# A change to a kernel

A Trainium2 kernel in raw Bass. Each change is traced through the code before it is run; then its result is given, and at the end why.

## The inputs

From the reference program:

~~~python
D_MODEL = 2048
BATCH = 1
SEQ = 256
DEPTH = 1
HEAD_DIM = 128
GRID_W = 64
Q_BLOCK = 128
EPS = 1e-6
A_HEADS = D_MODEL // (2 * HEAD_DIM)
A_KV_HEADS = A_HEADS // 4
A_GROUP = A_HEADS // A_KV_HEADS
A_ROPE_THETA = 10000.0
AXIAL_DIM = HEAD_DIM // 2
B_VDIM = 2 * HEAD_DIM
B_HEADS = D_MODEL // (2 * B_VDIM)
PARTIAL_ROPE_DIM = HEAD_DIM // 4
PARTIAL_ROPE_THETA = 500000.0
A_Q = A_HEADS * HEAD_DIM
A_KV = A_KV_HEADS * HEAD_DIM
B_QK = B_HEADS * 2 * HEAD_DIM
B_V = B_HEADS * B_VDIM
D_IN = A_Q + 2 * A_KV + 2 * B_QK + B_V
D_MIX = A_Q + B_V
D_FF = 5632
DEPTH_2 = 2
CTX_LEN = 256
POOL_WIDTH = D_MODEL // 4
CONV_WIDTH = D_MODEL // 4
NA_WIDTH = D_MODEL - POOL_WIDTH - CONV_WIDTH
MIX_WIDTH = POOL_WIDTH + NA_WIDTH + CONV_WIDTH
POOL_WINDOWS = (2, 4, 8, 16)
POOL_GROUP = POOL_WIDTH // len(POOL_WINDOWS)
NA_HEAD_DIM = 64
NA_HEADS = NA_WIDTH // NA_HEAD_DIM
NA_KH = 8
NA_KW = 16
ROPE_THETA = 10000.0
CONV_K = 31
NORM_EPS = 1e-6
LN_EPS = 1e-5
OFF_A_V = 0
def setup_inputs(seed=0):
    out = dict(first_inputs(seed))
    for name, value in second_inputs(seed + 1).items():
        if name != "x":
            out[name + "_2"] = value
    return out
def setup_inputs(seed=0):
    import zlib
    import numpy as np
    out = dict(_drawn_inputs(seed))
    spreads = {}
    factors = {'ffn1_norm': 5.081,
     'mix_norm': 3.025,
     'a_q_norm': 8.0,
     'a_k_norm': 8.0,
     'b_q_norm': 4.934,
     'b_k_norm': 4.578,
     'b_subln': 5.887,
     'ffn2_norm': 8.0,
     'out_norm': 2.875,
     'ctx_2': 2.794,
     'b_mod_2': 8.0,
     'norm_g_2': 8.0,
     'pool_scale_2': 4.243,
     'na_rpb_2': 24.703,
     'conv_dw_b_2': 57.762,
     'conv_ln_g_2': 42.021,
     'conv_ln_b_2': 64.0,
     'conv_pw_b_2': 60.247,
     'final_norm_g_2': 21.201}
    for name, (base, spread) in spreads.items():
        noise = np.random.default_rng([zlib.crc32(name.encode()), seed]).standard_normal(out[name].shape)
        drawn = base * np.exp(spread * noise) if base else spread * noise
        out[name] = __import__('jax').numpy.asarray(drawn.astype(out[name].dtype))
    for name, factor in factors.items():
        out[name] = (out[name] * factor).astype(out[name].dtype)
    return out
~~~

## The kernel

This version passes the check below. Parts that the changes do not touch are left out, as marked.

~~~python
from contextlib import ExitStack
import numpy as np
import concourse.bass as bass
from concourse import mybir
F32 = mybir.dt.float32
F32R = mybir.dt.float32r
ACT = mybir.ActivationFunctionType
ALU = mybir.AluOpType
AX = mybir.AxisListType.X
P = 128
D = 2048
KT = D // P
L = 256
CH = 512
# ... lines 15 to 18 left out
HD = 128
# ... lines 20 to 23 left out
GRID = 64
RPB_R, RPB_C = 15, 31
# ... lines 26 to 34 left out
def rope_tables():
    t = np.arange(L, dtype=np.float32)
    rows, cols = np.floor(t / GRID).astype(np.float32), (t % GRID).astype(np.float32)
# ... lines 38 to 56 left out
def bias_rows(rpb):
    q, k = np.arange(GRID)[:, None], np.arange(GRID)[None, :]
    first = np.clip(q - 8, 0, GRID - 16)
    cols = np.clip(k - q + RPB_C // 2, 0, RPB_C - 1)
# ... lines 61 to 66 left out
        self.pieces, self.taken, self.groups, self.fulls, self.turns = pieces, taken, groups, fulls, turns
def build(nc, a, out, xs_dram):
    ctx = ExitStack()
    with ctx:
# ... lines 71 to 78 left out
        S = {n: ctx.enter_context(nc.semaphore(n)) for n in sem_names}
        base = (nc.sbuf_base + 63) // 64 * 64
        top = [base]
        def at(name, offset, shape, dt=F32):
# ... lines 83 to 89 left out
        Q = 96 * K1
# ... lines 91 to 120 left out
        tm2 = at("tm2", Q + 32 * K1, [P, 2, CH])
        tm3 = at("tm3", Q + 40 * K1, [P, CH])
        sdg = at("sdg", Q + 100 * K1, [P, 4, P])
        zst2 = at("zst2", Q + 64 * K1, [P, KT, 2 * L])
        sqj2 = at("sqj2", Q + 36 * K1, [P, 2, CH])
        qkvg = at("qkvg", Q, [P, 4, 4, 2 * CH])
        ca = at("ca", Q, [P, 5, 4, CH])
# ... lines 128 to 131 left out
        gatb = at("gatb", Q + 48 * K1, [P, 2, D])
# ... lines 133 to 178 left out
        mx = keep("mx", [P, 2, 2])
# ... lines 180 to 186 left out
        ones = keep("ones", [P, P])
# ... lines 188 to 191 left out
        acc = [ctx.enter_context(nc.psum_tensor(f"acc{i}", [P, CH], F32)) for i in range(4)]
        tp = [ctx.enter_context(nc.psum_tensor(f"tp{i}", [P, CH], F32)) for i in range(2)]
        cgw = ctx.enter_context(nc.psum_tensor("cgw", [P, 2, CH], F32))
        cg = [cgw[:, i, :] for i in range(2)]
        phases = {}
        total = [0, 0, 0, 0, 0]
        def phase(name, pieces, taken, groups, fulls=0, turns=None):
# ... lines 199 to 202 left out
        DK = FT
# ... lines 204 to 218 left out
        CA = ((10, 0), (11, 1), (0, 3), (1, 4), (12, 2))
        for ly in range(2):
# ... lines 221 to 232 left out
        TG = ((1, 0, 0, 0), (1, 1, 2, 1), (0, 0, 8, 0), (2, 0, 4, 1), (2, 1, 6, 0), (3, 0, 18, 1), (3, 1, 20, 0),
# ... lines 234 to 267 left out
        def kt_of(n):
            u, half = spot(n)
            return 2 * u + half
# ... lines 271 to 276 left out
        def o_bank(nt, k):
            return tp[k % 2][:] if nt == 4 else (tp[0], tp[1], acc[2], acc[3])[k % 4][:, 0:L]
        O_TURNED = (0, 1, 2, 3, 12, 13, 14, 15)
        def head_rows(nt, n):
            k = kt_of(n) - 4
            return qkvg[:, 3, 0:nt, k * P:(k + 1) * P]
        def tok_tiles(v):
            return v.rearrange("p (t n) -> p t n", n=P)
        def shared(p):
            m, r = divmod(p, 4)
            return m % 2, 4 * (m // 2) + r
        def x_kt(p):
            return p if p < 4 else p // 2 + 2 if p % 2 == 0 and p <= 26 else None
# ... lines 290 to 300 stand in the diff
        def hi_piece(act, g):
            u, half = spot(g)
# ... lines 303 to 310 left out
        def mm3(pe, bank, act_hi, act_lo, slot, start, stop):
            pe.matmul(bank, act_hi, hi[:, slot, :], start=start, stop=False)
            pe.matmul(bank, act_lo, hi[:, slot, :], start=False, stop=False)
            return pe.matmul(bank, act_hi, lo[:, slot, :], start=False, stop=stop)
        def o_lo(kt, cols):
            return oT_lo[kt // 8][:, kt % 8, cols]
        def chunk_pieces(pe, src, nt, p0, kts, bank, free, after=None, before=None, apart=False, between=None):
            def product(j, t):
                if j == 0:
                    free(t)
                kt = kt_of(j)
                last = mm3(pe, bank[t][:], src(0, kt, t), src(1, kt, t), (p0 + j) % RING, j == 0, j == kts - 1)
                if j == kts - 1 and t < nt - 1:
                    last.then_inc(S["acc_done"], 1)
                if t == nt - 1:
                    last.then_inc(S["pieces_used"], 1)
            joint = kts - RING if apart else kts
            for j in range(joint):
                if before:
                    before(j)
                pe.wait_ge(S["lo_made"], p0 + j + 1)
                for t in range(nt):
                    product(j, t)
                if after:
                    after(j)
            for t in range(nt if apart else 0):
                for j in range(joint, kts):
                    if t == 0:
                        pe.wait_ge(S["lo_made"], p0 + j + 1)
                    product(j, t)
                    if after and t == nt - 1:
                        after(j)
                if between:
                    between(t)
# ... lines 345 to 349 left out
        def bank_done(eng, ph, nt, c, t, kts=16):
# ... lines 351 to 395 left out
        def mod_load(eng, n):
            wait(eng, "mod_done", n - 1)
            ly, m = divmod(n, MODS)
            cols = slice(m // 2 * P, (m // 2 + 1) * P)
# ... lines 400 to 403 left out
        def _(sp):
            def unit(g, src):
                wait(sp, "lo_made", 4 * ((g - RING) // 2) + g % 2 + 3 if g >= RING else 0)
                sp.dma_start(raw[:, g % RING, :].rearrange("p (j n) -> p j n", j=2), src).then_inc(S[f"raw{g % RING}"], 16)
# ... lines 408 to 444 left out
            for ly in range(2):
# ... lines 446 to 453 left out
                for k, (c, _) in enumerate(CA):
                    if k == 2:
                        wait(sp, "acc_taken", phases[f"ca{ly}"].taken)
# ... lines 457 to 483 left out
        def _(act):
# ... lines 485 to 487 left out
            def row_consts():
                act.dma_start(brow[0:96, :], a["b_mod_2"].rearrange("l (k p) -> (l k) p", p=P)).then_inc(S["rows_in"], 16)
                for k, nm_ in enumerate(("conv_dw_b_2", "conv_ln_g_2", "conv_ln_b_2")):
                    act.dma_start(brow[96 + 8 * k:104 + 8 * k, :],
                                  a[nm_].rearrange("l (k p) -> (l k) p", p=P)).then_inc(S["rows_in"], 16)
# ... lines 493 to 513 left out
            def square(junk, src, dst):
                wait(act, "sq_made", squares[0])
                squares[0] += 1
                act.activation(junk, src, ACT.Square, accum_out=dst).then_inc(S["sq_made"], 1)
# ... lines 518 to 521 left out
            def z_take(dst, ly, who, c):
                act.wait_ge(S["mods_made"], 2 * ly + who + 1)
                for f in range(2):
                    turned[0] += 1
                    act.wait_ge(S["zt_done"], turned[0])
                    for k in range(2):
                        kt = 4 * c + 2 * f + k
                        ins = act.activation(dst[:, kt, who * L:(who + 1) * L], tp[f][:, k * L:(k + 1) * L], ACT.Copy,
                                             scale=mA[:, who, kt:kt + 1])
                    ins.then_inc(S["zt_taken"], 1)
# ... lines 532 to 535 left out
            def z_hi(ph, n, streams):
                kt = kt_of(n)
                act.wait_ge(S["tg_full"], ph.fulls + later(streams) + n + 1)
# ... lines 539 to 542 left out
            def gate_up(ph, ly, extra):
# ... lines 544 to 547 left out
                for c in range(FC):
# ... lines 549 to 555 left out
                    for t in range(2):
                        gate_done(act, ph, c, 0, t)
                        act.activation(ub[:, t], acc[t][:], ACT.Silu, scale=rs[:, t:t + 1]).then_inc(S["gate_act"], 1)
                return u_hi
            def stream(p0, chunks, kts=16, last=False, after=None):
                for c in range(chunks):
                    for j in range(LOOK, kts + (0 if last and c == chunks - 1 else LOOK)):
                        hi_piece(act, p0 + kts * c + j)
                        if after:
                            after(c, j)
# ... lines 566 to 628 left out
            def at1_side(s):
# ... lines 630 to 644 left out
                for g in now(T_AT, s - 5):
                    act.wait_ge(S["tq_done"], g + 1)
                    c0 = TG[g][2]
# ... lines 648 to 736 left out
            z_take(zst, 0, 0, 3)
# ... lines 738 to 747 left out
                       .then_inc(S["x4_in"], 1)
            def ca1_side(c, j):
                n = x_kt(16 * c + j)
# ... lines 751 to 765 stand in the diff
            for ly in range(2):
                nt = NT[ly]
                z_side = (ca0_side, ca1_side)[ly]
                def ca_side(c, j, ly=ly, nt=nt, z_side=z_side):
                    z_side(c, j)
                    ph = phases[f"ca{ly}"]
                    if c in (2, 4) and 5 <= j < 5 + nt:
                        act.wait_ge(S["acc_taken"], ph.taken + c * nt)
                        t = j - 5
                        if c == 2:
                            act.activation(ca[:, 1, t], ca[:, 1, t], ACT.Sigmoid).then_inc(S["sig_made"], 1)
                        else:
                            act.activation(ca[:, 4, t], ca[:, 4, t], ACT.Silu).then_inc(S["ag_made"], 1)
# ... lines 779 to 786 left out
                    if (c, j) in pool_places(ly)[1]:
                        g = pool_places(ly)[1].index((c, j))
                        act.wait_ge(S["pl_done"], 4 * ly + g + 1)
                        act.activation(pdT[:, g, 0:nt * P], cg[g % 2][:, 0:nt * P], ACT.Copy).then_inc(S["pl_taken"], 1)
# ... lines 791 to 793 left out
                def gate_c(c, j, ly=ly, nt=nt):
                    if c == 0 and 5 <= j < 5 + nt:
                        act.wait_ge(S["acc_taken"], phases[f"ca{ly}"].taken + 5 * nt)
                        act.activation(gC[:, j - 5], ca[:, 2, j - 5], ACT.Silu).then_inc(S["gc_made"], 1)
                for k, (nm_, _, n_, _) in enumerate(SEGS[ly]):
                    stream(phases[f"s{ly}{nm_}"].pieces, n_, after=gate_c if k == 0 else None)
                U = 6 if nt == 4 else 4
                u0, v0, kinds = units, units // 2, kinds_of(nt)
                act.wait_ge(S["acc_taken"], phases[f"mx{ly}"].taken)
                act.activation(qkvg[:, 3, 0:nt], qkvg[:, 3, 0:nt], ACT.Silu).then_inc(S["gates_made"], 1)
# ... lines 804 to 815 left out
                def take_k(p):
                    act.wait_ge(S["cg_done"], cgs + 2 * p + 2)
                    act.activation(Tk[p % 2][:], cg[1][:], ACT.Copy).then_inc(S["cg_taken"], 1)
                def na_exp(u):
# ... lines 820 to 824 left out
                    else:
                        for t in range(2):
                            cols = slice(t * L, (t + 1) * L)
# ... lines 828 to 864 left out
                def o2_side(c, j, ly=ly, nt=nt):
                    if c == 0 and j < 16:
                        o_hi(j)
                    for i in gate_at(nt, c, j - 6):
                        who, k = strip_of(nt, i)
                        act.wait_ge(S["gs_done"], 8 * ly + i + 1)
                        act.activation(gatb[:, who, k * CH:(k + 1) * CH], cg[i % 2][:], ACT.Copy).then_inc(S["gs_taken"], 1)
                    if c == 0:
                        return
                    for t in range(nt):
                        if j == 5 + 2 * (t // 2) + t % 2:
                            act.wait_ge(S["acc_taken"], phases[f"o2{ly}"].taken + nt * (c - 1) + t + 1)
                            square(sqj2[:, t % 2], x4[:, t, (c - 1) * CH:c * CH], ssp[:, t, c - 1:c])
                    if ly == 0 and j == 10:
                        z_take(zst2, 1, 0, c - 1)
                    if ly == 0 and j == 12:
                        z_take(zst2, 1, 1, c - 1)
                    if c == 3 and j == 14:
                        act.activation(zs[:, 5:6], ones[:, 0:1], ACT.Sqrt)
                    if ly == 0 and c == 3 and j == 15:
                        last_sums(ly, nt)
                        z_take(zst2, 1, 0, 3)
# ... lines 887 to 903 left out
        def _(dve):
# ... lines 905 to 907 left out
            def group_lo(g, dst, dst_hi, src):
                dve.wait_ge(S["tg_hi"], g + 1)
                dve.tensor_tensor(dst, src, dst_hi, ALU.subtract).then_inc(S["tg_lo"], 1)
# ... lines 911 to 946 left out
            def z_diag(a, n, at=0):
                dve.wait_ge(S["rs_made"], norms[0])
                dve.tensor_tensor(sdg[:, at:at + n], ident[:].unsqueeze(1).broadcast_to([P, n, P]),
                                  zs[:, a:a + n].unsqueeze(2).broadcast_to([P, n, P]), ALU.mult).then_inc(S["s_diag"], 1)
            def z_full(ph, src, n, streams):
                f0 = ph.fulls + later(streams)
                wait(dve, "tg_lo", ph.groups - ph.fulls + f0 + n - 1)
                cols = slice(streams[0] * L, (streams[-1] + 1) * L)
                dve.tensor_tensor(tm2[:, n % 2, cols], src[:, kt_of(n), cols], cg[0][:, cols], ALU.mult)\
                   .then_inc(S["tg_full"], 1)
            def z_lo(ph, n, streams):
                kt = kt_of(n)
                dve.wait_ge(S["tg_hi"], ph.groups + later(streams) + n + 1)
                for who in streams:
                    cols = slice(who * L, (who + 1) * L)
                    ins = dve.scalar_tensor_tensor(out=hT[1][:, kt, cols], in0=tm2[:, n % 2, cols],
                                                   scalar=mB[:, who, kt:kt + 1], in1=hT[0][:, kt, cols].bitcast(F32),
                                                   op0=ALU.add, op1=ALU.subtract)
                ins.then_inc(S["tg_lo"], 1)
            def mod_part(n):
                ly, m = divmod(n, MODS)
# ... lines 968 to 976 left out
            def gate_up(ph, gates, ly, extra):
                def u_lo(c, f):
                    cols = slice(4 * c + 2 * f, 4 * c + 2 * f + 2)
# ... lines 980 to 1001 left out
            def down_proj(ph, ly, after, apart=False):
                for c in range(4):
                    for j in range(LOOK, DK + (0 if apart and c == 3 else LOOK)):
                        lo_piece(dve, ph.pieces + DK * c + j)
                        m, odd = divmod(DK * c + j - 3, 2)
                        if not odd and m in D_MODS:
                            mod_part(MODS * ly + 6 * FC + D_MODS.index(m))
                        after(c, j)
                    for t in range(1 if apart and c == 3 else 0, 2):
                        down_take(ph, c, t)
            def both_chunks(ph, take, after):
                for p in range(LOOK, 32 + LOOK):
                    lo_piece(dve, ph.pieces + p)
                    c = 0 if p < 16 + LOOK else 1
                    after(c, p - 16 * c)
                    if p == 30:
                        dve.wait_ge(S["acc_done"], ph.done + 1)
                        take(0, 0)
# ... lines 1020 to 1028 stand in the diff
                        lo_piece(dve, ph.pieces + 16 * c + j)
                        if extra:
                            extra(c, j - LOOK)
                        if after:
                            after(c, j)
                    for t in range(nt):
                        bank_done(dve, ph, nt, c, t)
                        evac(c, t)
            dve.memset(ones[:], 1.0).then_inc(S["cols_taken"], 1)
# ... lines 1038 to 1040 left out
            dve.tensor_copy(vec[:], acc[0][:, 0:NV]).then_inc(S["cols_taken"], 1)
# ... lines 1042 to 1045 left out
            def rows_take():
                dve.wait_ge(S["cols_made"], 2)
                for dst, c0, c1 in ((bmod[:], 0, 96), (cvec[:], 96, 120), (dw[:, 0, 0:124], P, P + 124),
                                    (dw[:, 1, 0:124], 2 * P, 2 * P + 124)):
                    dve.tensor_copy(dst, tp[0][:, c0:c1]).then_inc(S["cols_taken"], 1)
# ... lines 1051 to 1128 left out
            def k_scaled(pos, t):
                nh, c0 = (2, 0) if pos == 0 else (4, 4 * pos - 2)
# ... lines 1131 to 1254 left out
            def x_add(c, t):
                xv = x1[:, t, c * CH:(c + 1) * CH]
                dve.tensor_tensor(xv, acc[2 * (c % 2) + t][:], xv, ALU.add).then_inc(S["acc_taken"], 1)
# ... lines 1258 to 1315 left out
            def z_first(ph, src, streams):
                z_full(ph, src, 0, streams)
                z_full(ph, src, 1, streams)
                z_lo(ph, 0, streams)
            def z_next(ph, src, j, streams):
                if j < 16:
                    z_full(ph, src, j, streams)
                if j <= 16:
                    z_lo(ph, j - 1, streams)
            z_first(phases["n40"], zst, (0, 1))
            def ca0_side(c, j):
                if c == 0:
                    if j == 9:
                        dve.wait_ge(S["x4_in"], 2)
# ... lines 1330 to 1339 stand in the diff
                    dve.tensor_tensor(tm3[:], acc[3][:], gatb[:, 1, 3 * CH:D], ALU.mult).then_inc(S["tmp_made"], 1)
                    dve.wait_ge(S["tmp_made"], 16)
                    xv = x4[:, 3, 3 * CH:D]
                    dve.tensor_tensor(xv, tm3[:], xv, ALU.add).then_inc(S["acc_taken"], 1)
                if p == 14:
                    z_sums(2, 4, 2)
                    dve.tensor_scalar(zv[:, 2:4], zv[:, 2:4], 1.0 / D, EPS, ALU.mult, ALU.add)\
# ... lines 1347 to 1367 stand in the diff
                    if c == 2 and 8 <= j < 8 + nt:
                        t = j - 8
                        dve.wait_ge(S["sig_made"], 4 * ly + t + 1)
                        dve.tensor_tensor(ca[:, 0, t], ca[:, 0, t], ca[:, 1, t], ALU.mult).then_inc(S["glu_made"], 1)
                    if c == 3 and j in (4, 5, 6, 7):
                        k = 4 * ly + j - 4
                        dve.tensor_scalar(cv[:, j - 4], ones[:, 0:1].broadcast_to([P, 2 * L]), cvec[:, k:k + 1], None,
                                          ALU.mult).then_inc(S["conv_step"], 1)
                    if c == 4 and j in ((9, 10, 14, 15) if ly == 0 else (14, 15)):
# ... lines 1377 to 1381 left out
                        link(dve.tensor_tensor(ya[:, t], cg[t % 2][:], psc[:], ALU.mult))
                        dve.tensor_tensor(ya[:, t], ya[:, t], ca[:, 4, t], ALU.mult).then_inc(S["py_taken"], 1)
# ... lines 1384 to 1407 left out
                for nm_, c0, n_, snt in SEGS[ly]:
                    def tap(i, s, c0=c0):
                        j = i + c0
                        dve.wait_ge(S["conv_step"], j * 16 + (132 * ly + s + 1))
                        c, kk = s % 4, s // 4
                        yv = yT[:, c, 0:ns_, bass.ds(j * 4 + kk, L)]
# ... lines 1414 to 1421 stand in the diff
                    link(dve.bn_stats(bn[:, t], acc[t][:]))
                for t in range(nt):
# ... lines 1424 to 1428 left out
                U = 6 if nt == 4 else 4
                u0, v0, kinds = units, units // 2, kinds_of(nt)
                dve.wait_ge(S["acc_taken"], phases[f"mx{ly}"].taken)
                cg0 = 12 + 16 * ly
                G = U // 2
                def take_q(p):
                    dve.wait_ge(S["cg_done"], cg0 + 2 * p + 1)
                    dve.tensor_scalar(Tq[p % 2][:, 0:nt * P], cg[0][:, 0:nt * P], NA_D ** -0.5, None,
                                      ALU.mult).then_inc(S["cg_taken"], 1)
                def na_max(u):
# ... lines 1439 to 1451 left out
                    else:
                        for k in range(2):
                            cols = slice(k * L, (k + 1) * L)
# ... lines 1455 to 1467 left out
                def na_out(g):
                    t = kinds[2 * g % U][1]
                    n = 2 if t == 2 else 1
                    cols = slice(g % 2 * L, g % 2 * L + n * P)
                    block = qkvg[:, 3, t:t + n, g // G * P:(g // G + 1) * P]
                    dve.wait_ge(S["gt_done"], v0 + g + 1)
                    dve.tensor_copy(block, tok_tiles(acc[3][:, cols])).then_inc(S["gt_taken"], 1)
                    dve.wait_ge(S["o_done"], 12 + v0 + g + 1)
                    dve.wait_ge(S["gt_taken"], v0 + g + 1)
                    dve.tensor_tensor(block, tok_tiles(acc[2][:, cols]), block, ALU.mult).then_inc(S["o_taken"], 1)
# ... lines 1478 to 1487 left out
                def conv_gate(t):
# ... lines 1489 to 1494 left out
                    for k in range(2):
                        cols = slice(k * L, (k + 1) * L)
                        ins = dve.tensor_tensor(r2[k], tp[t % 2][:, cols], cpb[:, cols], ALU.add)
                    link(ins)
                    for k in range(2):
                        cols = slice(k * L, (k + 1) * L)
# ... lines 1501 to 1520 left out
                def o_low(n, ly=ly, nt=nt):
                    dve.wait_ge(S["tg_hi"], phases[f"mx{ly}"].groups + n + 1)
                    high, low = (h[:, kt_of(n), 0:nt * P] for h in hT)
# ... lines 1524 to 1531 left out
                def add_gated(i, t, ly=ly, nt=nt):
                    cols = bass.ds(i * CH, CH)
                    if t == 0:
                        if i == 0:
# ... lines 1536 to 1542 stand in the diff
                    xv = x4[:, t, cols]
                    dve.tensor_tensor(xv, tm2[:, t % 2], xv, ALU.add).then_inc(S["acc_taken"], 1)
                def o2_side(c, j, ly=ly, nt=nt):
                    if c == 0 and j < 16:
                        o_low(j)
                    for i in gate_at(nt, c, j):
                        who, k = strip_of(nt, i)
                        wait(dve, "gs_done", 8 * ly + i - 1)
                        if i == 0:
                            dve.wait_ge(S["tp_done"], phases[f"mx{ly}"].turns + 4)
                        dve.tensor_tensor(dg[:, i % 2].rearrange("p (k n) -> p k n", n=P),
                                          ident[:].unsqueeze(1).broadcast_to([P, 4, P]),
                                          mG[:, ly, who, 4 * k:4 * k + 4].unsqueeze(2).broadcast_to([P, 4, P]),
                                          ALU.mult).then_inc(S["gate_diag"], 1)
                    if ly == 0:
                        if c == 0 and j in (6, 9):
                            modulation(1, (6, 9).index(j))
                        if c == 3 and j == 15:
                            for t in range(2):
                                bank_done(dve, phases["o20"], 4, 3, t)
                                add_gated(3, t)
                            z_sums(0, 2, 14)
                            dve.tensor_scalar(zv[:, 0:2], zv[:, 0:2], 1.0 / D, EPS, ALU.mult, ALU.add)\
                               .then_inc(S["var_made"], 1)
                            z_reciprocal(0, 2)
                            z_diag(0, 2)
                            bank_done(dve, phases["o20"], 4, 3, 2)
                            add_gated(3, 2)
                    elif c and j in (9, 10):
                        dve.wait_ge(S["fin_in"], 16)
                        w_tile(x4, fgain[:, (c - 1) * CH:c * CH], j - 9, c - 1)
# ... lines 1574 to 1576 left out
                stream(phases[f"o2{ly}"], 4, nt, add_but_last, last=ly == 1, after=o2_side)
                if ly:
                    break
# ... lines 1580 to 1585 stand in the diff
            dve.tensor_scalar(zv[:, 0:2], zv[:, 0:2], 1.0 / D, EPS, ALU.mult, ALU.add).then_inc(S["var_made"], 1)
            z_reciprocal(0, 2)
            dve.wait_ge(S["rs_made"], norms[0])
# ... lines 1589 to 1591 left out
        def _(pe):
            def fill(bank, n):
                for _ in range(n):
                    pe.matmul(bank[:, 0:2 * P], ones[:], dw[:].rearrange("p a n -> p (a n)"), start=True, stop=True)
            z_turned = [0]
            def z_turn(src, t0, d0):
                for f in range(2):
                    z_turned[0] += 1
                    wait(pe, "zt_taken", z_turned[0] - 2)
                    for k in range(2):
                        for t in range(2):
                            cols = slice(d0 + (2 * f + k) * P, d0 + (2 * f + k + 1) * P)
                            ins = pe.transpose(tp[f][:, k * L + t * P:k * L + (t + 1) * P], src[:, t0 + t, cols], ident[:])
                    ins.then_inc(S["zt_done"], 1)
            def rows_over(n, c0, k, at=0):
                pe.wait_ge(S["s_diag"], n + 1)
                pe.matmul(cg[0][:, c0:c0 + k * P], ones[:], sdg[:, at:at + k].rearrange("p k n -> p (k n)"), start=True,
                          stop=True).then_inc(S["sbc_done"], 1)
            def begin(ph):
                pe.wait_ge(S["tg_lo"], ph.groups)
                wait(pe, "acc_taken", ph.taken)
            def x_turn(ph, c, ready=None):
                if ready:
# ... lines 1615 to 1659 left out
            def down_proj(ph, gates, u_turn, after, apart=False):
                def last_rows(j):
                    pe.wait_ge(S["tg_lo"], ph.groups - (2 if kt_of(j) < FT - 4 else 0))
                def beside(c, j):
                    if c == 0 and j == 3:
                        u_turn(FC - 1)
                    after(c, j)
                for c in range(4):
                    def free(t, c=c):
                        if c == 0:
                            pe.wait_ge(S["gate_act"], gates + 2 * FC)
                        else:
                            pe.wait_ge(S["acc_taken"], ph.taken + 2 * (c - 2) + t + 1)
# ... lines 1673 to 1678 stand in the diff
                                 lambda t, c=c: wait(pe, "acc_taken", ph.taken + nt * (c - 1) + t + 1 if c else
                                                     ph.taken + min(t + 1 - before, 0)))
            def stream2(ph, src, chunks, after, ready=None):
                for c in range(chunks):
                    def free(t, c=c):
                        wait(pe, "acc_taken", ph.taken + 2 * (c - 2) + t + 1)
                    def used(h, kt, t, c=c):
                        if c == 0 and ready and (h, t) == (0, 0):
                            ready(kt)
                        return src(h, kt, t)
                    chunk_pieces(pe, used, 2, ph.pieces + 16 * c, 16, acc[2 * (c % 2):2 * (c % 2) + 2], free,
                                 lambda j, c=c: after(c, j))
            def h1_tile(h, kt, t):
                return h1[h][:, kt, t * P:(t + 1) * P]
            def hT_tile(h, kt, t):
# ... lines 1694 to 1697 left out
            pe.transpose(acc[0][:, 0:NV], vrow[:], ident[0:NV, 0:NV]).then_inc(S["cols_made"], 1)
# ... lines 1699 to 1723 left out
            def heads_turn(g):
                pos, half, _, bank = TG[g]
# ... lines 1726 to 1732 left out
                for e in range(2):
                    for t in range(2):
                        c0 = (2 * half + e) * HD
# ... lines 1736 to 1758 left out
            def head_values(q):
                pe.wait_ge(S["cg_taken"], q + 1)
                wait(pe, "oh_lo", q)
                c0 = (2 + q // 4) * HD
# ... lines 1763 to 1843 left out
            rows_over(0, L, 2, 2)
            fill(cg[1], 3)
            pe.wait_ge(S["w_made"], 8)
            z_turn(cst, 0, 0)
            fill(cg[1], 2)
            rows_over(1, 0, 2)
            fill(cg[1], 4)
            def ca1_side(c, j):
# ... lines 1852 to 1858 stand in the diff
                    c, j = shared(p)
                    kt = kt_of(j)
                    if c == 0:
                        pe.wait_ge(S["tg_lo"], nph.groups + j + 1)
                    pe.wait_ge(S["lo_made"], ph.pieces + p + 1)
                    for t in range(2):
                        if j == 0:
                            pe.wait_ge(S["acc_taken"], ph.taken - 4 + 2 * c + t + 1)
                        last = mm3(pe, acc[2 * c + t][:], hT_tile(0, kt, t), hT_tile(1, kt, t), (ph.pieces + p) % RING,
                                   j == 0, j == KT - 1)
                        if j == KT - 1 and t == 0:
                            last.then_inc(S["acc_done"], 1)
                    last.then_inc(S["pieces_used"], 1)
# ... lines 1872 to 1880 stand in the diff
                nt = NT[ly]
                def ca_side(c, j, ly=ly, nt=nt):
                    if ly:
                        ca1_side(c, j)
                    if (c, j) == (2, 13) or (c, j) == (3, 3):
                        c0 = 0 if c == 2 else 2
                        pe.wait_ge(S["glu_made"], 4 * ly + nt)
                        wait(pe, "zt_taken", z_turned[0])
                        if c0:
                            pe.wait_ge(S["yt_taken"], 4 * ly + 2)
                        for k in range(c0, c0 + 2):
                            for t in range(nt):
                                ins = pe.transpose(tp[k % 2][:, t * P:(t + 1) * P], ca[:, 0, t, k * P:(k + 1) * P], ident[:])
                            ins.then_inc(S["yt_done"], 1)
                    if (c, j) in pool_places(ly)[0]:
                        g = pool_places(ly)[0].index((c, j))
                        if g == 0:
                            pe.wait_ge(S["ca_const_in"], 48 * (ly + 1))
                            pe.wait_ge(S["acc_taken"], phases[f"ca{ly}"].taken + 3 * nt)
                            pe.wait_ge(S["tg_lo"], phases[f"ca{ly}"].groups)
                        if g >= 2:
                            pe.wait_ge(S["pl_taken"], 4 * ly + g - 1)
                        for s in range(nt // 2):
                            for i in range(2):
                                ins = pe.matmul(cg[g % 2][:, s * L:(s + 1) * L], ca[:, 3, 2 * s + i, g * P:(g + 1) * P],
                                                pmat[:, i, g, :], start=(i == 0), stop=(i == 1))
                        ins.then_inc(S["pl_done"], 1)
                    if c == 4 and j in ((4, 5, 10, 11) if ly == 0 else (9, 10)):
# ... lines 1909 to 1913 left out
                        for g in range(4):
                            ins = pe.matmul(cg[t % 2][:, g * P:(g + 1) * P], pdT[:, g, t * P:(t + 1) * P], wpool[:, g, :],
                                            start=True, stop=True)
                        ins.then_inc(S["py_done"], 1)
                z_stream(phases[f"ca{ly}"], phases[f"n4{ly}"], nt, ca_side)
# ... lines 1919 to 1932 stand in the diff
                def normed_turn(t):
                    pe.wait_ge(S["z_made"], (5 if ly else 0) + t + 2)
                    if t >= 2:
                        pe.wait_ge(S["s_made"], (4 if ly else 0) + t - 1)
                    for c in range(4):
                        ins = pe.transpose(cg[t % 2][:, c * P:(c + 1) * P], zb[:, t % 2, c * P:(c + 1) * P], ident[:])
# ... lines 1939 to 1948 left out
                U = 6 if nt == 4 else 4
# ... lines 1950 to 1974 left out
                def na_turn(u):
                    pe.wait_ge(S["p_made"], 16 + u0 + u + 1)
                    pe.wait_ge(S["pt_taken"], max(u0 + u - 1, 0))
                    for j in range(4):
                        src = pr[:, u % 4, j * P:(j + 1) * P] if kinds[u % U][1] < 2 else \
# ... lines 1980 to 1982 left out
                def na_gate(g):
                    t, c0 = kinds[2 * g % U][1], g % 2 * L
# ... lines 1985 to 1990 left out
                def na_values(g):
                    t, c0 = kinds[2 * g % U][1], g % 2 * L
# ... lines 1993 to 2034 left out
                def o_turn(n, ly=ly, nt=nt, ring=ring):
# ... lines 2036 to 2040 left out
                    for t in range(nt):
                        src = ya[:, t, kt * P:(kt + 1) * P] if kt < 4 else gC[:, t, (kt - 12) * P:(kt - 11) * P]
# ... lines 2043 to 2046 left out
                def o2_side(c, j, ly=ly, nt=nt, ring=ring, o_turn=o_turn):
                    if c == 0 and j + ring in O_TURNED:
                        o_turn(j + ring)
                    for i in gate_at(nt, c, j - 1):
                        pe.wait_ge(S["gate_diag"], 8 * ly + i + 1)
                        wait(pe, "gs_taken", 8 * ly + i - 1)
                        pe.matmul(cg[i % 2][:], ones[:], dg[:, i % 2], start=True, stop=True).then_inc(S["gs_done"], 1)
                    if ly == 0 and c and j in (8, 10):
                        t0 = j - 8
                        pe.wait_ge(S["acc_taken"], phases["o20"].taken + 4 * (c - 1) + t0 + 2)
                        z_turn(x4, t0, (c - 1) * CH)
                ph = phases[f"o2{ly}"]
                for c in range(4):
# ... lines 2060 to 2072 stand in the diff
                    pe.wait_ge(S["gs_taken"], 8)
                    rows_over(2, 0, 2)
                    fill(cg[1], 4)
        @block.gpsimd
        def _(pool):
# ... lines 2078 to 2096 left out
            for k, nm_ in enumerate(("a_q_norm", "a_k_norm", "b_q_norm", "b_k_norm")):
                pool.dma_start(gbc[:, k], row_bc(a[nm_], P)).then_inc(S["rope_in"], 16)
            for k, nm_ in enumerate(("b_lambda_q1", "b_lambda_k1", "b_lambda_q2", "b_lambda_k2")):
                pool.dma_start(lamv[:, k], row_bc(a[nm_], P)).then_inc(S["rope_in"], 16)
# ... lines 2101 to 2111 left out
            for ly in range(2):
# ... lines 2113 to 2117 left out
                if ly == 1:
                    pool.wait_ge(S["conv_step"], 132)
                    pool.wait_ge(S["tg_full"], phases["n41"].fulls + 16 + 6)
# ... lines 2121 to 2142 left out
    arrays.update(cosa=cosa, sina=sina, cosb=cosb, sinb=sinb, cosn=cosn, sinn=sinn, pmat=pool_matrices(),
                  ident=np.eye(P, dtype=np.float32))
# ... lines 2145 to 2151 left out
~~~

## The check

Each version is built for the chip and then run in the instruction-level simulator with its race detector on. The run must end, and the outputs must be finite and agree with the reference within bounds. A version can fail by a data race, a semaphore race, a deadlock, NaN or inf, wrong values, a read of memory that it has not written, or a refusal by the build. The simulator fills memory that was never written with NaN and refuses most reads of bytes that still belong to an earlier tile.

## Change 1, to the kernel above

~~~diff
--- before.py
+++ after.py
@@ -290,11 +290,13 @@
         def pool_places(ly):
             return (((3, 6), (3, 7), (3, 10), (3, 11)), ((3, 11), (3, 12), (3, 15), (3, 16))) if ly == 0 else \
                 (((3, 13), (3, 14), (4, 1), (4, 2)), ((4, 2), (4, 3), (4, 6), (4, 7)))
+        def first_bank(nt, c):
+            return 2 * (c % 2) if nt == 2 else 0
         def later(streams):
             return 16 if streams == (1,) else 0
-        def ctx_kts(c, j, behind=0):
-            n, r = divmod(16 * c + j - 30, 2)
-            return [n] if r == behind and 0 <= n < 16 else []
+        def ctx_kts(p):
+            n, r = divmod(p - 30, 2)
+            return [n] if r == 0 and 0 <= n < 16 else []
         def raw_piece(g):
             u, half = spot(g)
             return raw[:, u % RING, half * CH:(half + 1) * CH]
@@ -751,15 +753,15 @@
                 if n is not None:
                     z_hi(phases["n41"], n, (0,))
                 if c == 0:
-                    if j == 10:
-                        act.wait_ge(S["acc_taken"], phases["ca1"].taken)
-                        z_take(zst2, 1, 1, 3)
                     if j in (12, 13):
                         t = j - 12
+                        act.wait_ge(S["acc_taken"], phases["ca1"].taken)
                         square(sqj2[:, t], x4[:, 2 + t, 3 * CH:D], ssp[:, 2 + t, 3:4])
                     if j == 15:
                         z_root(2, 4)
-                for n in ctx_kts(c, j):
+                if 16 * c + j == 28:
+                    z_take(zst2, 1, 1, 3)
+                for n in ctx_kts(16 * c + j):
                     z_hi(phases["n41"], n, (1,))
             units = 0
             cgs = 12
@@ -1020,9 +1022,9 @@
                         dve.wait_ge(S["pieces_used"], ph.pieces + 28)
                         take(0, 1)
                 dve.wait_ge(S["acc_done"], ph.done + 2)
-                take(1, 0, 2)
+                take(1, 0)
                 dve.wait_ge(S["pieces_used"], ph.pieces + 32)
-                take(1, 1, 2)
+                take(1, 1)
             def stream(ph, chunks, nt, evac, last=False, extra=None, after=None, first=0):
                 for c in range(first, chunks):
                     for j in range(LOOK, 16 + (0 if last and c == chunks - 1 else LOOK)):
@@ -1330,10 +1332,12 @@
                     z_next(phases["n40"], zst, j, (0, 1))
             def ca1_side(c, j):
                 ph, p = phases["n41"], 16 * c + j
-                n, m = x_kt(p), x_kt(p - 1)
+                n, m = x_kt(p + 1), x_kt(p - 1)
+                if m is not None and p < 4:
+                    z_lo(ph, m, (0,))
                 if n is not None:
                     z_full(ph, zst2, n, (0,))
-                if m is not None:
+                if m is not None and p >= 4:
                     z_lo(ph, m, (0,))
                 if p == 4:
                     bank_done(dve, phases["o20"], 4, 3, 3)
@@ -1347,21 +1351,21 @@
                        .then_inc(S["var_made"], 1)
                 if p == 16:
                     z_reciprocal(2, 4)
-                if p == 27:
+                if p == 22:
                     z_diag(2, 2)
-                for n in ctx_kts(c, j):
+                for n in ctx_kts(p + 1):
                     if n == 0:
                         dve.wait_ge(S["sbc_done"], 4)
                     z_full(ph, zst2, n, (1,))
-                for n in ctx_kts(c, j, 1):
+                for n in ctx_kts(p - 1):
                     z_lo(ph, n, (1,))
             units = 0
             for ly in range(2):
                 nt = NT[ly]
-                def ca_take(i, t, bank=0, ly=ly):
+                def ca_take(i, t, ly=ly, nt=nt):
                     if i == 0 and t == 0:
                         dve.wait_ge(S["xs_out"], XS_OUT[ly])
-                    dve.tensor_copy(ca[:, CA[i][1], t], acc[bank + t][:]).then_inc(S["acc_taken"], 1)
+                    dve.tensor_copy(ca[:, CA[i][1], t], acc[first_bank(nt, i) + t][:]).then_inc(S["acc_taken"], 1)
                 z_side = (ca0_side, ca1_side)[ly]
                 def ca_side(c, j, ly=ly, nt=nt, z_side=z_side):
                     z_side(c, j)
@@ -1414,8 +1418,9 @@
                         av = cv[:, c, 0:nt * P].rearrange("p (s n) -> p s n", n=L)
                         dve.scalar_tensor_tensor(out=av, in0=yv, scalar=dw[:, ly, bass.ds(j * 16 + s, 1)], in1=av,
                                                  op0=ALU.mult, op1=ALU.add).then_inc(S["conv_step"], 1)
-                    def take4(i, t, c0=c0):
-                        dve.tensor_copy(qkvg[:, c0 // 2, t, bass.ds(i * CH, CH)], acc[t][:]).then_inc(S["acc_taken"], 1)
+                    def take4(i, t, c0=c0, nm_=nm_, snt=snt):
+                        bank = acc[first_bank(snt, i + (nm_ == "q")) + t]
+                        dve.tensor_copy(qkvg[:, c0 // 2, t, bass.ds(i * CH, CH)], bank[:]).then_inc(S["acc_taken"], 1)
                     stream(phases[f"s{ly}{nm_}"], n_, snt, take4, extra=tap, after=rope if nm_ == "v" else None)
                 for t in range(nt):
                     dve.wait_ge(S["cf_done"], (4 if ly else 0) + t + 1)
@@ -1536,7 +1541,7 @@
                             dve.wait_ge(S["x4r_in"], 32 if ly == 0 else 48)
                         dve.wait_ge(S["gs_taken"], 8 * ly + nt // 2 * (i + 1))
                     dve.wait_ge(S["acc_taken"], phases[f"o2{ly}"].taken + t - 1 + nt * i)
-                    dve.tensor_tensor(tm2[:, t % 2], acc[t][:], gatb[:, t // 2, cols], ALU.mult)\
+                    dve.tensor_tensor(tm2[:, t % 2], acc[first_bank(nt, i) + t][:], gatb[:, t // 2, cols], ALU.mult)\
                        .then_inc(S["tmp_made"], 1)
                     v = (16 if ly else 0) + t + 1 + nt * i
                     dve.wait_ge(S["tmp_made"], v)
@@ -1580,6 +1585,7 @@
                 dve.wait_ge(S["acc_taken"], phases["ca1"].taken - 1)
                 dve.wait_ge(S["sbc_done"], 3)
                 z_first(phases["n41"], zst2, (0,))
+                z_full(phases["n41"], zst2, 2, (0,))
             for t in range(2):
                 w_tile(x4, fgain[:, 3 * CH:D], t, 3)
             z_sums(0, 2, 0)
@@ -1673,6 +1679,11 @@
                     chunk_pieces(pe, lambda h, kt, t: uT[h][:, kt, t * P:(t + 1) * P], 2, ph.pieces + DK * c, DK,
                                  acc[2 * (c % 2):2 * (c % 2) + 2], free, lambda j, c=c: beside(c, j),
                                  last_rows if c == 0 else None, apart and c == 3)
+            def pair_stream(ph, src, chunks, odd):
+                for c in range(chunks):
+                    b = first_bank(2, c + odd)
+                    chunk_pieces(pe, src, 2, ph.pieces + 16 * c, 16, acc[b:b + 2],
+                                 lambda t, c=c: pe.wait_ge(S["acc_taken"], ph.taken + 2 * (c - 2) + t + 1))
             def stream(ph, src, chunks, nt, before):
                 for c in range(chunks):
                     chunk_pieces(pe, src, nt, ph.pieces + 16 * c, 16, acc,
@@ -1852,7 +1863,7 @@
                 if (c, j) == (0, 8):
                     pe.wait_ge(S["acc_taken"], phases["ca1"].taken)
                     z_turn(x4, 2, 3 * CH)
-                if (c, j) == (1, 12):
+                if (c, j) == (1, 9):
                     rows_over(3, L, 2)
             def z_stream(ph, nph, nt, after):
                 for p in range(32 if nt == 2 else 0):
@@ -1872,9 +1883,10 @@
                     after(*divmod(p, 16))
                 for c in range(2 if nt == 2 else 0, 5):
                     def free(t, c=c):
-                        pe.wait_ge(S["acc_taken"], ph.taken - 4 + t + 1 if c == 0 else ph.taken + t + 1 if nt == 2 and c == 2
+                        pe.wait_ge(S["acc_taken"], ph.taken - 4 + t + 1 if c == 0 else ph.taken + 2 * (c - 2) + t + 1 if nt == 2
                                    else ph.taken + nt * (c - 1) + t + 1)
-                    chunk_pieces(pe, hT_tile, nt, ph.pieces + 16 * c, 16, acc, free, lambda j, c=c: after(c, j),
+                    b = first_bank(nt, c)
+                    chunk_pieces(pe, hT_tile, nt, ph.pieces + 16 * c, 16, acc[b:b + nt], free, lambda j, c=c: after(c, j),
                                  (lambda j: pe.wait_ge(S["tg_lo"], nph.groups + j + 1)) if c == 0 else None)
             units, cgs = 0, 12
             for ly in range(2):
@@ -1919,14 +1931,17 @@
                 pe.wait_ge(S["tg_lo"], phases[f"ca{ly}"].groups)
                 before = nt
                 for nm_, _, n_, snt in SEGS[ly]:
-                    stream(phases[f"s{ly}{nm_}"], hT_tile, n_, snt, before=before)
+                    if snt == 2:
+                        pair_stream(phases[f"s{ly}{nm_}"], hT_tile, n_, int(nm_ == "q"))
+                    else:
+                        stream(phases[f"s{ly}{nm_}"], hT_tile, n_, snt, before=before)
                     before = snt
                 pe.wait_ge(S["py_taken"], 4 * ly + nt)
                 fill(cg[0], 4)
                 pe.wait_ge(S["conv_step"], 132 * (ly + 1))
                 pe.wait_ge(S["yt_taken"], 4 * (ly + 1))
                 for t in range(nt):
-                    pe.wait_ge(S["acc_taken"], phases[f"mx{ly}"].taken - nt + t + 1)
+                    pe.wait_ge(S["acc_taken"], phases[f"mx{ly}"].taken - 4 + t + 1)
                     for c in range(4):
                         ins = pe.transpose(acc[t][:, c * P:(c + 1) * P], cv[:, c, t * P:(t + 1) * P], ident[:])
                     ins.then_inc(S["cf_done"], 1)
@@ -2060,13 +2075,16 @@
                     def free(t, c=c, ph=ph, nt=nt, ly=ly):
                         if c == 0:
                             pe.wait_ge(S["o_taken"], o_total(ly + 1))
-                        else:
+                        elif nt == 4:
                             pe.wait_ge(S["acc_taken"], ph.taken + nt * (c - 1) + t + 1)
+                        elif c > 1:
+                            pe.wait_ge(S["acc_taken"], ph.taken + nt * (c - 2) + t + 1)
                     def x_ready(t):
                         if t == 2:
                             pe.wait_ge(S["acc_taken"], phases["ca1"].taken - 2)
                             z_turn(x4, 0, 3 * CH)
-                    chunk_pieces(pe, hT_tile, nt, ph.pieces + 16 * c, 16, acc, free, lambda j, c=c: o2_side(c, j),
+                    b = first_bank(nt, c)
+                    chunk_pieces(pe, hT_tile, nt, ph.pieces + 16 * c, 16, acc[b:b + nt], free, lambda j, c=c: o2_side(c, j),
                                  (lambda j, ly=ly: pe.wait_ge(S["tg_lo"], phases[f"mx{ly}"].groups + j + 1))
                                  if c == 0 else None, c == 3, x_ready if c == 3 else None)
                 if ly == 0:
~~~

### Trace

1. Hunks in order.
- Helpers: new `first_bank(nt, c)` (0 or 2 when nt is 2, otherwise 0); `ctx_kts` now takes one position p.
- ACT `ca1_side`: `z_take(zst2, 1, 1, 3)` moves from p=10 to p=28; its `acc_taken` wait moves to the squares.
- DVE `both_chunks`: drops the bank argument of `take`.
- DVE `ca1_side`: `z_full` runs one position earlier, `z_lo` precedes it for p<4, and `z_diag(2, 2)` moves from p=27 to p=22. Touches tm2, sdg, cg[0], `tg_full`, `tg_lo`, `s_diag`.
- `ca_take`, `take4`, `add_gated`: read the bank given by `first_bank`.
- DVE, before layer 1: an extra `z_full(..., 2, (0,))`.
- PE: new `pair_stream`; `rows_over(3, L, 2)` moves from (1,12) to (1,9); new `free` counts and bank slices in `z_stream`, the SEGS streams and o2; the transposes before `cf_done` wait on `taken - 4 + t + 1`.

2. Banks in ca1. The joint part writes `acc[2 * c + t]` for c=0,1, and `first_bank(2, c)` gives 0 and 2, so the takes agree. Chunk 2 (banks 0,1) waits for `ph.taken + t + 1`, chunk 0's take. Chunk 3 (banks 2,3) waits for `ph.taken + 2 + t + 1`, chunk 1's take. Chunk 4 (banks 0,1) waits for `+4 + t + 1`, chunk 2's. Each bank is emptied before its reuse.

3. SEGS of layer 1. The tuples of SEGS are not printed. With q first, as `odd` implies, its chunk 0 uses banks 2,3 and waits for `ph.taken - 4 + t + 1`, which is ca chunk 3's take of those banks. Its chunk 1 uses banks 0,1 and waits for `ph.taken - 2 + t + 1`, ca chunk 4's. A two-tile segment after a four-tile one has `odd`=0: chunk 0 waits for takes of tiles 0,1 and chunk 1 for tiles 2,3 of the preceding four. `take4` uses the same parity. The `cf_done` transposes into acc[0], acc[1] wait for the last-but-one pair, which held those banks. Later use of acc[2] and acc[3] follows values made by `take_q` or the Silu, both behind the full `mx` count.

4. o2 of layer 1. Chunk 0 is in banks 0,1 and chunk 1 in 2,3, with no wait in `free` for c=1. Could acc[2] or acc[3] still be read, since `o_bank` uses them for nt=2? Chunk 0 waits for `o_taken`, and its pieces wait for `tg_lo` up to `mx.groups + 16`, which follows all 16 `o_low`, and `o_low` follows `tg_hi`. Those readers are finished before c=1. Chunk 2 waits for chunk 0's takes, chunk 3 for chunk 1's. `add_gated` reads the same pair.

5. DVE order of the token groups. `z_first` plus the new line gives full 0, full 1, lo 0, full 2. At p=2: lo 1, full 3. At p=3: lo 2, full 4. At p=4: lo 3. At p=5: full 5, lo 4. At p=7: full 6, lo 5. `z_full` n waits for `tg_lo` of n-2: full 3 needs lo 1, full 4 needs lo 2, full 5 needs lo 3, each already issued on DVE. tm2 is therefore not overwritten early and there is no circular wait. The early p<4 swap is what makes full 3 and full 4 possible.

6. Context groups. Full n is at p=29+2n, ACT's `z_hi` at 30+2n, lo at 31+2n. Full n waits for lo n-2, issued at 27+2n. Does the later `z_take` at ACT p=28 reach zst2 kt 12 to 15 before DVE reads them? For n≥2, full n follows lo n-2, which waits for `tg_hi` from an ACT instruction after `z_take` in the strict FIFO. For n=0,1 the kt depends on `spot`, whose body is left out; nothing printed puts them in 12 to 15. tp is next reused at (2,13) behind `zt_taken`.

7. The moved `rows_over(3, L, 2)`. It is a matmul into `cg[0][:, L:2L]`, behind only `pe.wait_ge(S["s_diag"], n + 1)`. cg[0] is `cgw[:, 0, :]`, 512 fp32, one 2 KiB bank. During the token stream DVE's `z_full(..., (0,))` reads `cg[0][:, 0:L]`, the same bank on all partitions. Before the change, full 15 ran at p=26 (`x_kt(26)`=15) and `z_diag` at p=27. DVE is a FIFO, so the fourth `s_diag` came after every token read of cg[0].

8. Now `z_diag(2, 2)` is at p=22. After it on DVE: p=23 gives `x_kt(24)`=14, so full 14, then lo 13; p=25 gives `x_kt(26)`=15, so full 15. Thus `s_diag` no longer covers fulls 14 and 15.

9. Does another PE wait cover them? `z_stream` calls `after(*divmod(p, 16))`, and (1,9) is p=25. `shared(25)` has m=6, r=1, so c=0, j=13. PE waits for `tg_lo >= nph.groups + 14`, meaning lo 13 at DVE p=23; full 14 is ahead of it and is covered. PE also waits for `lo_made >= ph.pieces + 26`. In `both_chunks`, `lo_piece(dve, ph.pieces + p)` comes before `after(c, p - 16 * c)`, so that increment is before full 15 at p=25.

10. So full 15, reading `cg[0][:, 0:L]`, and the matmul writing `cg[0][:, L:2L]` have no printed order between them. lo 15 at p=27 would cover it, but PE asks for that only at j=15, p=27, after `rows_over`; at the old place (1,12) it had been met. The columns are disjoint, but the Trainium skill's page "PSUM — Partial Sum Buffer" says that TensorE writing and VectorE reading one bank and quadrant at once collide even at disjoint columns, and that guarding must be by bank and quadrant. DVE usually runs some pieces ahead, so an actual overlap in time is possible rather than certain; the missing edge is there on every schedule.

11. Weighing. The bank rotation closes on its counts, tm2 closes on `tg_lo`, and the z_take move closes on ACT order apart from the unprinted `spot`. What remains is the unordered PE write against DVE read in cg[0], created by moving `z_diag` to 22 and `rows_over` to (1,9). It changes no values by itself, and no wait is left unmet. The forecast is a PSUM bank conflict found by the race detector; a pass is the alternative if only overlapping bytes or overlapping times count.

Verdict before the run: it fails with a data race (chance of passing: 36 in 100).

### Result

The version failed with a data race.

~~~text
PsumBankConflict: PSUM bank conflict (core 0): PE WRITE(cgw) and the earlier DVE READ(cgw) both use PSUM bank 6, partitions 0-31, and nothing orders them: the earlier instruction is DVE instruction #3432 and engine PE is only synchronized with DVE instructions through #3431.
Prior Instruction I-14455 : DVE TensorTensor wait:S[tg_lo]>=118 out=[dt.float32@tm2_88_set+512:[[1024, 128], [1, 256]]] in=[dt.float32@zst2_91_set+7680:[[8192, 128], [1, 256]], dt.float32@cgw_set:[[1024, 128], [1, 256]]] op=AluOpType.mult  update:S[tg_full]++1
Current Instruction I-30602 :  PE Matmult wait:S[s_diag]>=4 out=[dt.float32@cgw_set+256:[[1024, 128], [1, 256]]] in=[dt.float32@sdg_90_set:[[512, 128], [1, 256]], dt.float32@ones_147_set:[[128, 128], [1, 128]]] start_tensor_calc=True stop_tensor_calc=True tile_size=(128, 128) tile_position=(0, 0)  update:S[sbc_done]++1
~~~

## Trying a fix

Step 10 found this: the DVE read `zst2`+7680 is full 15, waiting for `tg_lo`>=118; PE's write at `cgw`+256 waits only for `s_diag`>=4. A repair needs lo 15 before it. `(1, 11)` is the earliest printed place after that wait, keeping `z_diag` at 22.

~~~diff
--- before.py
+++ after.py
@@ -1864,5 +1864,5 @@
                     pe.wait_ge(S["acc_taken"], phases["ca1"].taken)
                     z_turn(x4, 2, 3 * CH)
-                if (c, j) == (1, 9):
+                if (c, j) == (1, 11):
                     rows_over(3, L, 2)
             def z_stream(ph, nph, nt, after):
~~~

At p=27, `shared` gives c=0, j=15, so PE waits for lo 15 before `after` issues `rows_over`; full 15 precedes lo 15 on DVE. DVE needs `sbc_done` 4 only at p=29, after the pieces and lo that PE needs at p=27, so no circular wait appears. The remaining risk is a hidden fault in the later bank rotation or in left-out lines, though its printed counts close. Chance of passing: 84 in 100.

The patched version passed the check.

The pass means that the check found no unordered pair left in cg[0] and no fault in the bank rotation or its waits; it does not test any hunk of the change alone, and the patched version was not run on a chip. The patch cures the fault with a wait PE already had. It gives up two of the three places by which `rows_over` moved earlier; `z_diag` stays at p=22.

The repair did not need lo 15. At p=25 DVE issues full 15 and then lo 14, and PE waits for lo 14 at p=26, where `shared(26)` gives c=0, j=14. By the printed code `(1, 10)` would therefore also put the matmul after full 15 and give up only one place; that version was not run.

## Why change 1 failed

The rule is bank-wide: the Trainium skill's page "PSUM — Partial Sum Buffer" says that a TensorE write and a VectorE read of one bank and quadrant collide even at disjoint columns. Before the change, the DVE queue put full 15 at p=26 ahead of `z_diag` at p=27, so `s_diag` covered it. On a chip, overlap in time would raise `PSUM_COLLISION` and can corrupt the read; whether they overlap there was not run.

The trace in hindsight. The forecast was right. Steps 8 to 10 decided it, and they hold: `s_diag` no longer covers full 15, `shared(25)` gives only lo 13, and `lo_made` stops short of the read. Step 7 supplied the bank.

The alternative left in step 11, that only overlapping bytes might count, is settled: disjoint columns of one bank were refused. Its "changes no values by itself" is too strong for a chip, where a colliding read can return wrong data.

Step 3 guessed the order of SEGS. Step 5 starts its trips at p=2 although `LOOK` is not printed. Step 6 names its reliance on `spot`. The patched version passed with those parts unchanged, so the check found no fault in them, but that does not prove each reading. Step 10's "DVE usually runs some pieces ahead" is a guess about timing that the finding does not need.

To carry over. When a producer such as `z_diag` and its matmul are moved earlier, list every access by another engine to the same PSUM bank and quadrant that the old queue position put ahead of the semaphore increment, and find a wait that covers it, whatever columns it touches.
